# A change to a kernel

A Trainium2 kernel in raw Bass. Each change is traced through the code before it is run; then its result is given, and at the end why.

## The inputs

From the reference program:

~~~python
D_MODEL = 1024
BATCH = 1
SEQ = 512
DEPTH = 1
DEC_BATCH = 8
DEC_SEQ = 16
PAST_LEN = 256
CHUNK = 64
WINDOW = 128
N_BACK = WINDOW // CHUNK
ATTN_WIDTH = D_MODEL // 2
HEAD_DIM = 64
N_HEADS = ATTN_WIDTH // HEAD_DIM
N_KV_HEADS = 2
Q_PER_KV = N_HEADS // N_KV_HEADS
KV_WIDTH = N_KV_HEADS * HEAD_DIM
SSM_WIDTH = D_MODEL - ATTN_WIDTH
SSM_GROUP = 16
SSM_GROUPS = SSM_WIDTH // SSM_GROUP
SSM_STATE = 64
PROJ_WIDTH = ATTN_WIDTH + 2 * KV_WIDTH + SSM_WIDTH
N_EXPERT_GROUPS = 4
EXPERTS_PER_GROUP = 8
N_EXPERTS = N_EXPERT_GROUPS * EXPERTS_PER_GROUP
TOP_K = 2
D_EXPERT = D_MODEL // 2
EPS = 1e-6
NEG = -1e30
kernel_name = 'hymba_swa_sink_s5_hmoe_stream_step'
~~~

The reference program's inputs, by name, type and shape:

~~~text
x_prompt: float32 [1, 512, 1024]
x_sample: float32 [8, 16, 1024]
cache_k: float32 [1, 8, 128, 2, 64]
cache_v: float32 [1, 8, 128, 2, 64]
state_ssm_re: float32 [1, 8, 32, 64]
state_ssm_im: float32 [1, 8, 32, 64]
g_norm_mix: float32 [1, 1024]
w_in: float32 [1, 1024, 1280]
attn_sinks: float32 [1, 8]
ssm_a_re: float32 [1, 32, 64]
ssm_a_im: float32 [1, 32, 64]
ssm_log_dt: float32 [1, 32]
ssm_b_re: float32 [1, 32, 64, 16]
ssm_b_im: float32 [1, 32, 64, 16]
ssm_c_re: float32 [1, 32, 16, 64]
ssm_c_im: float32 [1, 32, 16, 64]
ssm_d: float32 [1, 512]
w_glu: float32 [1, 512, 512]
b_glu: float32 [1, 512]
g_attn_out: float32 [1, 512]
g_ssm_out: float32 [1, 512]
w_out: float32 [1, 1024, 1024]
g_norm_ffn: float32 [1, 1024]
w_router_group: float32 [1, 1024, 4]
b_router_group: float32 [1, 4]
w_router_expert: float32 [1, 1024, 32]
b_router_expert: float32 [1, 32]
w_exp_gate: float32 [1, 32, 1024, 512]
w_exp_up: float32 [1, 32, 1024, 512]
w_exp_down: float32 [1, 32, 512, 1024]
g_final: float32 [1024]
~~~

## The kernel

This version passes the check below. Parts that the changes do not touch are left out, as marked.

~~~python
from contextlib import ExitStack
import numpy as np
import concourse.bass as bass
from concourse import mybir
F32 = mybir.dt.float32
BF16 = mybir.dt.bfloat16
I32 = mybir.dt.int32
U32 = mybir.dt.uint32
ALU = mybir.AluOpType
ACT = mybir.ActivationFunctionType
AX = mybir.AxisListType
P = 128
D = 1024
SEQ = 512
NB, LS = 8, 16
TOK = SEQ + NB * LS
NT = TOK // P
KD = D // P
HD = 64
NKV, QPK = 2, 4
WIN = 128
NK = WIN + LS
G, GC, NS = 32, 16, 64
R = G // 2
T = 8
NC = TOK // T
NCP = SEQ // T
W = 512
GB = W // P
# ... lines 30 to 32 left out
TT = 64
KH = DE // P
# ... lines 35 to 41 stand in the diff
MAGIC = 1.5 * 2.0 ** 23
TWO_PI = (6.28125, 0.0019350051879882812, 3.019916050561733e-07)
def build(nc, a, o):
    with ExitStack() as ctx:
# ... lines 46 to 49 left out
        slot = [sb(f"slot{i}", [P, 12288]) for i in range(2)]
# ... lines 51 to 54 left out
        sum_w = slot[0][:, 0:4096].rearrange("p (r i m) -> p r i m", r=R, i=2)
        conv_w = slot[0][:, 4096:8192].rearrange("p (g m) -> p g m", g=G)
        out_tab = slot[0][:, 8192:12288].rearrange("p (r i t c) -> p r i t c", r=R, i=2, t=T)
        bp = conv_w.rearrange("p (r i) (s c) -> p r i s c", i=2, s=T)
        tab_tmp = [slot[0][:, 8192 + 2048 * i:10240 + 2048 * i] for i in range(2)]
        u_stage = slot[0][:, 0:2560].rearrange("p (b s n) -> p b s n", b=GB, s=T)
        rot_tmp = [slot[0][:, 1024 * i:1024 * i + 1024].rearrange("p (r n) -> p r n", r=R)
                   for i in range(3)]
        w_u = slot[1][:, 0:4096].rearrange("p (k n) -> p k n", k=KD)
        w_qkv = slot[1][:, 4096:10240].rearrange("p (k n) -> p k n", k=KD)
# ... lines 65 to 70 stand in the diff
        decay = slot[0][:, 3072:4096].rearrange("p (r n) -> p r n", r=R)
        x_t = reg_h.rearrange("p (k t) -> p k t", k=KD)
        spare = slot[0][:, 2560:3584]
        states = reg_h[:, 0:2560].rearrange("p (r i n) -> p r i n", r=R, i=2)
        mix_sq = reg_h[:, 0:2560].rearrange("p (b t) -> p b t", b=GB)
        dec_tmp = reg_h[:, 4608:5120].rearrange("p (i r b) -> p i r b", i=4, r=R)
        skip_tmp = reg_h[0:GC, 4608:5120].rearrange("p (g c) -> p g c", g=G)
        y_t = reg_h[:, 2560:5120].rearrange("p (b t) -> p b t", b=GB)
        mix_t = y_t
        roll = [reg_h[:, 2560 + 1024 * i:3584 + 1024 * i].rearrange("p (r n) -> p r n", r=R) for i in range(2)]
        x_sq = reg_x.rearrange("p (k t) -> p k t", k=KD)
        u_c = reg_x[:, 0:2560].rearrange("p (g n) -> p g n", g=G)
        y_g = reg_x[:, 0:2560].rearrange("p (b t) -> p b t", b=GB)
        attn_t = reg_x[:, 2560:5120].rearrange("p (h t) -> p h t", h=QPK)
        q_t = reg_f[:, 0:2560].rearrange("p (h t) -> p h t", h=QPK)
        kd_t = reg_f[:, 2560:3712].rearrange("p (b n) -> p b n", b=NB)
        v_old = reg_f[:, 3712:4736].rearrange("p (b n) -> p b n", b=NB)
        resid = reg_f.rearrange("p (i n) -> p i n", i=NT)
        k_t = sb("k_t", [P, TOK])
        kv_row = sb("kv_row", [P, NT, 256])
        sums = sb("sums", [P, 2, R, NC])
        sums_f = sums[:].rearrange("p i r n -> p (i r n)")
        v_t = sums_f[:, 1920:2560]
        v_new = sums[0:LS, 0].rearrange("p r n -> p (r n)")[:, 0:NB * P].rearrange("p (b n) -> p b n", b=NB)
        kv_f = kv_row[:].rearrange("p i n -> p (i n)")
        rstd_row = sb("rstd_row", [P, TOK])
        probs = sb("probs", [P, 2, 1024])
# ... lines 98 to 103 stand in the diff
        a_re, a_im = tables[:, 0:R], tables[:, R:2 * R]
        ssm_b, ssm_c = [tables[:, 2 * R + 2 * R * GC * n:2 * R + 2 * R * GC * (n + 1)]
                        .rearrange("p (i r c) -> p i r c", i=2, r=R) for n in range(2)]
        av_sqr = tables[:, 2 * R:2 * R + 512]
        h0 = tables[:, 2 * R + 4 * R * GC:TABLES].rearrange("p (i r b) -> p i r b", i=2, r=R)
        bbar = sb("bbar", [P, 2, R, GC])
        bbar_f = bbar[:].rearrange("p i r c -> p (i r c)")
        pw = sb("pw", [P, 2, T, R])
        prep = sb("prep", [P, 32, R])
        h_last = sb("h_last", [P, 2, R])
        h_dec = sb("h_dec", [P, 2, R, NB])
# ... lines 115 to 117 left out
        before = sb("before", [P, P])
# ... lines 119 to 125 left out
        skip = sb("skip", [GC, G])
# ... lines 127 to 130 left out
        stat = sb("stat", [P, 8, NT])
# ... lines 132 to 134 left out
        both, place, le_m = [kv_f[:, 640 + 160 * n:800 + 160 * n].rearrange("p (i e) -> p i e", i=NT)
                             for n in range(3)]
# ... lines 137 to 165 left out
        gate_m = [slot[0][:, 0:4096], slot[1][:, 0:4096], band[:, 4096:8192], band[:, 0:4096]]
        up_m = [slot[0][:, 4096:8192], slot[1][:, 4096:8192], band[:, 8192:12288]]
        down_m = [slot[0][:, 8192:12288], slot[1][:, 8192:12288], band[:, 12288:16384]]
        gate_w, up_w = [halves(x) for x in gate_m], [halves(x) for x in up_m]
        down_w = [[x[:, D * k:D * k + D] for k in range(KH)] for x in down_m]
        pp = [ctx.enter_context(nc.psum_tensor(f"pair{i}", [P, 2, 512], F32)) for i in range(4)]
# ... lines 172 to 182 left out
        got = [slot[0][:, 2048 * i:2048 * i + 2048].rearrange("p (k n) -> p k n", k=2) for i in range(NT)]
        fin = [slot[1][:, 1024 * i:1024 * i + 1024] for i in range(NT)]
        u_scr = nc.dram_tensor("u_scr", [W, T, NC], F32).ap()
        y_scr = nc.dram_tensor("y_scr", [W, T, NC], F32).ap()
# ... lines 187 to 189 left out
        names = """
            in_cols in_tables in_small in_x0 in_x1 in_x2 in_x3 in_w_u in_w_k in_w_qkv in_w_att in_attn in_resid in_rows
            out_w
            y_kept y_shift decay_used streams_ready hf_kept idx_ps idx_ready y_moved row_in gu_half sg_half h_half ht_half htc_half hid_seen row_asked
# ... lines 194 to 208 stand in the diff
        got_in = [s[f"got{i}"] for i in range(NT)]
        def logits(i):
            return pp[3][:, 1, 256:256 + NR] if i == 2 else pp[3][:, 0, NR * i:NR * i + NR]
        block = ctx.enter_context(nc.Block())
        def tiles_of(eng, e):
            first = eng.value_load(first_i[0:1, bass.ds(e, 1)], min_val=0, max_val=TILES_MAX - 1)
            end = eng.value_load(first_i[0:1, bass.ds(e + 1, 1)], min_val=1, max_val=TILES_MAX)
            return first, end
        gate_v, up_v, down_v = a["w_exp_gate"], a["w_exp_up"], a["w_exp_down"]
        @block.sync
        def _(sp):
# ... lines 220 to 229 left out
            sp.dma_start(v_old, a["cache_v"].rearrange("b k n -> k b n")).then_inc(s["in_attn"], 16)
            sp.wait_ge(s["proj_ps"], 6)
            sp.dma_start(w_att, a["w_out"][:, 0:GB]).then_inc(s["in_w_att"], 16)
            for b in range(GB):
                sp.wait_ge(s["u_out"], b + 1)
                sp.dma_start(u_scr[b * P:(b + 1) * P], u_stage[:, b]).then_inc(s["u_stored"], 16)
            sp.wait_ge(s["u_stored"], 16 * GB)
            sp.wait_ge(s["rstd_ps"], 1)
            us = u_scr.rearrange("(g c) s n -> s c g n", c=GC)
            for t in range(T):
                sp.dma_start(u_c[GC * t:GC * t + GC], us[t]).then_inc(s["u_in"], 16)
            sp.wait_ge(s["kv_out"], 3)
            for n, name in enumerate(("k", "v")):
                sp.dma_start(o[f"new_{name}_prompt"], kv_row[:, NT - 2, P * n:P * n + P])\
                    .then_inc(s["cache_out"], 16)
                for b in range(NB):
                    sp.dma_start(o[f"new_{name}_sample"][b, WIN - LS:WIN, :],
                                 kv_row[LS * b:LS * b + LS, NT - 1, P * n:P * n + P]).then_inc(s["cache_out"], 16)
                sp.dma_start(o[f"new_{name}_sample"][:, 0:WIN - LS, :], a[f"cache_{name}"][:, LS:WIN, :])\
# ... lines 249 to 251 left out
            for t in range(T):
                sp.dma_start(conv_w[GC * t:GC * t + GC, :, GC * t:P], kern[0:GC, :, 0:P - GC * t])\
                    .then_inc(s["conv_in"], 16)
            rows_of = lambda x: x.rearrange("(i p) n -> p i n", p=P)
            sp.wait_ge(s["sc_ps"], 16)
            sp.wait_ge(s["streams_ready"], 1)
            sp.dma_start(resid[:, 0:2], rows_of(a["x_rows"])[:, 0:2]).then_inc(s["in_resid"], 16)
            sp.wait_ge(s["conv_in"], 16 * T)
            sp.dma_start(w_ssm, a["w_out"][:, GB:KD]).then_inc(s["out_w"], 16)
            sp.wait_ge(s["states_done"], 3)
# ... lines 262 to 273 stand in the diff
                sp.dma_start(gate_m[g], gate_v[e]).then_inc(gate_in[g], 16)
            def load_up(q, e):
                sp.dma_start(up_m[q], up_v[e]).then_inc(up_in[q], 16)
# ... lines 277 to 283 stand in the diff
            sp.wait_ge(s["av_ps"], NT)
            sp.dma_start(resid[:, 2:NT], rows_of(a["x_rows"])[:, 2:NT]).then_inc(s["in_resid"], 16)
            sp.dma_start(w_r, a["w_router"].rearrange("(p k) n -> p k n", k=KD)).then_inc(s["in_rows"], 16)
# ... lines 287 to 292 stand in the diff
            load_up(1, 1)
            for i in range(NT - 1):
                sp.wait_ge(s["op_out"], NT + i + 1)
                sp.dma_start(rows_of(resid_scr)[:, i], resid[:, i, :]).then_inc(s["resid_kept"], 16)
                sp.wait_ge(s["ffn_done"], i + 1)
                sp.dma_start(hf_rows[i], hf[i]).then_inc(s["hf_kept"], 16)
            sp.wait_ge(s["op_ps"], 2 * NT)
            load_gate(1, 1)
            load_gate(2, 2)
            sp.wait_ge(s["op_out"], 2 * NT)
            sp.dma_start(rows_of(resid_scr)[:, NT - 1], resid[:, NT - 1, :]).then_inc(s["resid_kept"], 16)
# ... lines 304 to 312 left out
            load_gate(3, 3)
            sp.wait_ge(s["pos_done"], 1)
            def load_expert(n, e, more):
# ... lines 316 to 318 left out
                if more:
                    load_gate((n + 1) % 4, e + 1)
# ... lines 321 to 330 left out
            sp.dma_start(resid, rows_of(resid_scr)).then_inc(s["resid_back"], 16)
# ... lines 332 to 340 left out
            sp.wait_ge(s["cache_out"], 16 * 2 * (NB + 2))
        @block.gpsimd
        def _(pool):
# ... lines 344 to 386 left out
            pool.sem_inc(s["pow_ready"], 1)
# ... lines 388 to 415 left out
            for n in range(1, GB):
                pool.wait_ge(s["mixsq_done"], n + 1)
# ... lines 418 to 436 left out
            with pool.Fori(0, NE) as e:
                first, end = tiles_of(pool, e)
                pool.wait_ge(s["base_step"], e + first + 1)
# ... lines 440 to 487 left out
        def _(pe):
# ... lines 489 to 518 left out
            def chunk_sums(h):
# ... lines 520 to 522 left out
                for j in range(4):
                    r = 4 * q + j
                    for m in range(2):
                        ins = pe.matmul(pp[2][HD * m:HD * m + HD, i, NC * j:NC * j + NC],
                                        sum_w[:, r, i, HD * m:HD * m + HD], u_c[:, 2 * r + m, :],
                                        start=True, stop=True)
                ins.then_inc(s["sum_ps"], 1)
            def kernels(q):
                if q >= 1:
                    pe.wait_ge(s["kern_out"], 2 * q)
                for j in range(4):
                    r = 4 * q + j
                    for table, out in ((ssm_c, slice(P * j, P * j + GC)), (None, slice(P * j + GC, P * j + P))):
                        for i in range(2):
                            for m in range(2):
                                rows = slice(HD * m, HD * m + HD)
                                right = out_tab[rows, r, i, 0:T - 1, :] if table is None else table[rows, i, r, :]
                                ins = pe.matmul(pp[2][0:GC, m, out], bbar[rows, i, r, :], right,
                                                start=i == 0, stop=i == 1)
# ... lines 542 to 552 stand in the diff
                        for m in range(2):
                            rows = slice(HD * m, HD * m + HD)
                            ins = pe.matmul(out[m], out_tab[rows, r, i].rearrange("p t c -> p (t c)"),
# ... lines 556 to 561 stand in the diff
                    ins = pe.transpose(pp[3][:, n // 4, P * (n % 4):P * (n % 4) + P], x[:, P * i:P * i + P], ident[:])
                ins.then_inc(s["kv_ps"], 1)
            def scores(n):
# ... lines 565 to 571 left out
                for h in range(2):
                    for v in range(NKV):
                        rows = slice(HD * v, HD * v + HD)
                        ins = pe.matmul(sc[:, 2 * v + h, lo:256], q_t[rows, 2 * hp + h, P * m:P * m + P],
                                        k_t[rows, P * (m - 1) + lo:P * (m + 1)], start=True, stop=True)
                        if h == 1:
                            ins.then_inc(s["sc_ps"], 1)
            def turn_probs(n):
# ... lines 580 to 582 left out
                if n >= 1:
                    pe.wait_ge(s["pt_out"], n)
                pr = soft[n % 3].rearrange("p (h n) -> p h n", h=QPK)
                for kt in range(0 if m else 1, 2):
                    for h in range(QPK):
                        ins = pe.transpose(pp[1][:, kt, P * h:P * h + P], pr[:, h, P * kt:P * kt + P], ident[:])
                ins.then_inc(s["pt_ps"], 1)
            def weighted(m):
                pe.wait_ge(s["pt_out"], 2 * m + 2)
                if m >= 1:
                    pe.wait_ge(s["attn_done"], m)
                first = 0 if m else 1
                for kt in range(first, 2):
                    for v in range(NKV):
                        ins = pe.matmul(pp[3][HD * v:HD * v + HD, 0, :],
                                        kv_row[:, m - 1 + kt, P + HD * v:P + HD * v + HD],
                                        turned[kt][:, 512 * v:512 * v + 512], start=kt == first, stop=kt == 1)
                ins.then_inc(s["av_ps"], 1)
            def squares(m):
                pe.wait_ge(s["av_sq"], m + 1)
                if m == NT - 1:
                    pe.wait_ge(s["rs_done"], 1)
                sq = rstd_row if m == NT - 1 else av_sqr
                for h in range(QPK):
# ... lines 607 to 624 stand in the diff
            pe.matmul(pp[2][:, 0, :], ones[:], x_sq[:, 0, 0:SEQ], start=True, stop=True)
            pe.matmul(pp[2][:, 1, 0:P], ones[:], x_sq[:, 0, SEQ:TOK], start=True, stop=True).then_inc(s["rstd_ps"], 1)
# ... lines 627 to 633 left out
            for n in range(8):
                if n < 3:
                    project(7 + n)
                elif n == 3:
                    for q in range(4):
                        turn_bp(q)
                elif n == 4:
                    pe.wait_ge(s["bp_out"], 8)
                    pe.wait_ge(s["u_in"], 16 * T)
                    for h in range(8):
                        chunk_sums(h)
                elif n < 7:
# ... lines 646 to 661 left out
            pe.wait_ge(s["attn_done"], 2)
            pe.wait_ge(s["sc_read"], 8)
            pe.wait_ge(s["pt_out"], 8)
            for t in range(2):
                for n in range(2):
                    out_project(t, n)
            pe.wait_ge(s["conv_in"], 16 * T)
            pe.wait_ge(s["kern_out"], 8)
            pe.wait_ge(s["states_done"], 3)
            for q in range(4):
# ... lines 672 to 713 stand in the diff
            for n in range(GB):
                if n == 1:
                    squares(NT - 1)
                if n >= 2:
                    pe.wait_ge(s["sig_done"], n - 1)
                for k in range(GB):
                    if n == 0:
                        pe.wait_ge(s["gelu_done"], k + 1)
                    pe.matmul(pp[n % 2][:, 0, :], w_glu[:, k, P * n:P * n + P], y_g[:, k, 0:512],
                              start=k == 0, stop=k == GB - 1)
                    ins = pe.matmul(pp[n % 2][:, 1, 0:P], w_glu[:, k, P * n:P * n + P], y_g[:, k, 512:TOK],
                                    start=k == 0, stop=k == GB - 1)
                ins.then_inc(s["glu_ps"], 1)
            def router_turn(i):
                pe.wait_ge(s["op_out"], NT + i + 1)
                if i >= 1:
                    pe.wait_ge(s["xf_out"], i)
                for k in range(KD):
                    ins = pe.transpose(pp[0][:, k // 4, P * (k % 4):P * (k % 4) + P], resid[:, i, k:D:KD],
                                       ident[:])
                ins.then_inc(s["xf_tr"], 1)
            def router(i):
                pe.wait_ge(s["xf_out"], i + 1)
                xf = probs[:, i % 2].rearrange("p (k t) -> p k t", k=KD)
                if i == 0:
                    pe.wait_ge(s["w_r_done"], 1)
                elif i == 3:
                    pe.wait_ge(s["lg_read"], 1)
                to = logits(i)
                for k in range(KD):
# ... lines 744 to 760 stand in the diff
                                        ones[:, 0:1], start=True, stop=True)
                    ins.then_inc(s["ssq_ps"], 1)
# ... lines 763 to 793 left out
            def expert(n, e, rounds):
                g, q, e_n = n % 4, n % 3, n
                gates, loads = rounds * 3 + (n // 4 + 1), rounds * 4 + (n // 3 + 1)
                first, end = tiles_of(pe, e)
# ... lines 798 to 838 left out
            pe.wait_ge(s["diag_done"], 1)
# ... lines 840 to 844 left out
            for n, i in enumerate(by_pe):
# ... lines 846 to 850 left out
                ins.then_inc(s["summed"], 1)
        @block.scalar
        def _(act):
# ... lines 854 to 874 left out
            def bp_copy(h):
                act.wait_ge(s["bp_tr"], h + 1)
                act.copy(sum_w[:, 2 * h:2 * h + 2], pp[2][:, h % 2, :].rearrange("p (r i m) -> p r i m", r=2, i=2))\
                    .then_inc(s["bp_out"], 1)
            def sum_copy(h):
                q, i = h // 2, h % 2
                act.wait_ge(s["sum_ps"], h + 1)
                act.copy(sums[:, i, 4 * q:4 * q + 4, :],
                         pp[2][:, i, 0:4 * NC].rearrange("p (r n) -> p r n", r=4)).then_inc(s["sum_out"], 1)
            kv = kern[0:GC].rearrange("p (r m) n -> p r m n", m=2)
            def kern_copy(h):
                q, m = h // 2, h % 2
                act.wait_ge(s["kern_ps"], h + 1)
                act.copy(kv[:, 4 * q:4 * q + 4, m, :],
                         pp[2][0:GC, m, :].rearrange("p (r n) -> p r n", r=4)).then_inc(s["kern_out"], 1)
            uv = u_c.rearrange("p (r m) n -> p r m n", m=2)
            def ssm_copy(h):
# ... lines 892 to 898 stand in the diff
                for h in range(rows):
                    dst, x = src(h)
# ... lines 901 to 903 left out
            def pt_copy(n):
                act.wait_ge(s["pt_ps"], n + 1)
                if n < 8:
                    for kt in range(0 if n >= 2 else 1, 2):
                        ins = act.copy(turned[kt].rearrange("p (v u n) -> p v u n", v=2, u=2)[:, :, n % 2],
                                       pp[1][:, kt, :].rearrange("p (v n) -> p v n", v=2))
# ... lines 910 to 917 stand in the diff
                return lambda h: (pr[:, h, lo:256], pr[:, h, lo:256])
            def stream(j):
                pr = soft[(8 + j) % 3][:, 0:3 * NK].rearrange("p (b n) -> p b n", b=3)
                sc = pp[0][:, j % 2, 0:3 * NK].rearrange("p (b n) -> p b n", b=3)
                return lambda b: (pr[:, b, :], sc[:, b, :])
            def square_out(m):
                act.wait_ge(s["av_ps"], m + 1)
# ... lines 925 to 927 left out
            def rs_root(n, part):
                act.wait_ge(s["rs_done"], n + 1)
                act.activation(part, part, ACT.Sqrt).then_inc(s["rs_act"], 1)
            exps(0, QPK, unit(0))
            exps(1, QPK, unit(1))
            for n in range(8):
                if n == 3:
                    act.wait_ge(s["u_stored"], 16 * GB)
                    act.wait_ge(s["rot_done"], 1)
                    for h in range(8):
                        bp_copy(h)
                elif n == 4:
                    for h in range(8):
                        sum_copy(h)
                elif 5 <= n < 7:
# ... lines 943 to 948 left out
                    square_out(n // 2)
# ... lines 950 to 970 stand in the diff
            for n in range(GB):
                act.wait_ge(s["glu_ps"], n + 1)
                act.activation(mix_sq[:, n, 0:512], pp[n % 2][:, 0, :], ACT.Sigmoid, bias=b_glu[:, n:n + 1])
                act.activation(mix_sq[:, n, 512:TOK], pp[n % 2][:, 1, 0:P], ACT.Sigmoid, bias=b_glu[:, n:n + 1])\
                    .then_inc(s["sig_done"], 1)
# ... lines 976 to 981 stand in the diff
                act.activation(stat[:, 4, i:i + 1], stat[:, 4, i:i + 1], ACT.Sqrt).then_inc(s["ffn_sqrt"], 1)
            for i in range(NT):
                act.wait_ge(s["op_out"], NT + i + 1)
                act.activation(sums_f[:, 0:D], resid[:, i, :], ACT.Square, accum_out=stat[:, 3, i:i + 1])\
# ... lines 986 to 991 left out
                act.copy(probs[:, i % 2], pp[0][:].rearrange("p b n -> p (b n)")).then_inc(s["xf_out"], 1)
# ... lines 993 to 1003 left out
            with act.Fori(0, NE) as e:
                first, end = tiles_of(act, e)
                with act.Fori(first, end) as w:
# ... lines 1007 to 1011 left out
                    act.copy(hid_t[:, 0:2], htp[0].rearrange("p (k t) -> p k t", k=2)).then_inc(s["htc_half"], 1)
                    act.wait_ge(s["ht_ready"], w + 1)
                    act.copy(hid_t[:, 2:4], htp[1].rearrange("p (k t) -> p k t", k=2)).then_inc(s["ht_copied"], 1)
                    act.wait_ge(s["y_ready"], w + 1)
                    act.wait_ge(s["y_kept"], 16 * w + 48)
                    act.copy(y_out, yp).then_inc(s["y_copied"], 1)
            for i in range(NT):
                if i in by_pe:
                    act.wait_ge(s["summed"], i // 2 + 1)
                else:
                    act.wait_ge(s["fin_sq"], i // 2 + 1)
                act.activation(fin[i], by_pe[i] if i in by_pe else resid[:, i, :], ACT.Square, accum_out=stat[:, 5, i:i + 1])\
                    .then_inc(s["fin_ss"], 1)
                act.wait_ge(s["fin_ms"], i + 1)
                act.activation(stat[:, 6, i:i + 1], stat[:, 6, i:i + 1], ACT.Sqrt).then_inc(s["fin_sqrt"], 1)
        @block.vector
        def _(dve):
# ... lines 1029 to 1033 left out
            tt, ts, stt = dve.tensor_tensor, dve.tensor_scalar, dve.scalar_tensor_tensor
# ... lines 1035 to 1061 left out
            ins.then_inc(s["sq_sum"], 1)
# ... lines 1063 to 1078 left out
            def proj_out(n):
                dve.wait_ge(s["proj_ps"], n + 1)
                t = pp[n % 2] if n < 6 else pp[2]
                if n >= 6:
# ... lines 1083 to 1085 left out
                    tt(out[:, NCP:NC, :], t[:, 1, 0:P].rearrange("p (n s) -> p n s", s=T),
                       rstd_row[:, SEQ:TOK].rearrange("p (n s) -> p n s", s=T), ALU.mult).then_inc(s["u_out"], 1)
# ... lines 1088 to 1134 left out
            def step_table(i):
                t1, t2 = [x[:, 0:R * (T - 1) * GC].rearrange("p (r s c) -> p r s c", r=R, s=T - 1) for x in tab_tmp]
                pr, pi = [pw[:, n, 1:T, :].rearrange("p s r -> p r s").unsqueeze(3).to_broadcast([P, R, T - 1, GC])
# ... lines 1138 to 1148 left out
            def rotations(first, end):
                re, im = rot
                if first == 0:
                    step(dve.memset(re[:, :, 0:1], 1.0))
                    step(dve.memset(im[:, :, 0:1], 0.0))
                    dve.wait_ge(s["pow_ready"], 1)
# ... lines 1155 to 1220 left out
            def before_exp(n, rows, src, sink):
# ... lines 1222 to 1230 left out
                ts(neg, m, -1.0, None, ALU.mult).then_inc(s["neg_done"], 1)
# ... lines 1232 to 1239 left out
            def masked(n):
                m, hp = n // 2, n % 2
                lo = 0 if m else P
                pr = soft[n % 3].rearrange("p (h n) -> p h n", h=QPK)[:, :, lo:256]
                sc = pp[0][:].rearrange("p b (h n) -> p (b h) n", h=2)[:, :, lo:256]
                dve.wait_ge(s["sc_ps"], 2 * n + 2)
                if n >= 3:
                    dve.wait_ge(s["pt_ps"], n - 2)
                tt(pr, sc, mask[:, lo:256].unsqueeze(1).to_broadcast([P, QPK, 256 - lo]), ALU.add)\
                    .then_inc(s["sc_read"], 1)
                dve.wait_ge(s["sc_read"], n + 1)
                before_exp(n, QPK, pr, sink_row[:].rearrange("p (v u h) -> p v u h", v=2, u=2)[:, :, hp])
            def unit_out(n):
                lo = 0 if n >= 2 else P
                pr = soft[n % 3].rearrange("p (h n) -> p h n", h=QPK)
                after_exp(n, QPK, lambda h: pr[:, h, lo:256])
            def attn_out(m):
# ... lines 1257 to 1262 left out
                else:
                    for h in range(QPK):
                        ins = ts(attn_t[:, h, SEQ:TOK].rearrange("p (b t) -> p b t", b=NB),
                           src.rearrange("p (b h t) -> p b h t", b=NB, h=QPK)[:, :, h, :],
                           g_attn[:, h:h + 1], None, ALU.mult)
                ins.then_inc(s["attn_done"], 1)
            def group_norm(n, part, sums_of):
                dve.wait_ge(s["ssq_ps"], (NT - 1, NT, NT + 1)[n])
                ts(part, sums_of, 1.0 / W, EPS, ALU.mult, ALU.add).then_inc(s["rs_done"], 1)
                dve.wait_ge(s["rs_act"], n + 1)
# ... lines 1273 to 1280 stand in the diff
            kv_rows()
            proj_out(6)
            masked(1)
            rotations(0, 4)
            for n in range(8):
# ... lines 1286 to 1292 left out
                if n == 1:
                    rotations(4, 6)
                    dve.sem_inc(s["rot_done"], 1)
                elif n in (3, 4):
# ... lines 1297 to 1299 left out
                elif n == 6:
# ... lines 1301 to 1303 left out
            group_norm(0, stat[:, 1, 0:NT - 1], pp[3][:, 1, 0:NT - 1])
            dve.wait_ge(s["in_resid"], 16)
            op_out(0)
            op_out(1)
            def stream_in(j):
                nb = min(3, NB - 3 * j)
                n = 8 + j
                dve.wait_ge(s["sc_ps"], n + 9)
                sc = pp[0][:, j % 2, 0:nb * NK].rearrange("p (b n) -> p b n", b=nb)
                dve.wait_ge(s["pt_ps"], n - 2)
                before_exp(n, nb, sc, None)
            def stream_out(j):
                pr = soft[(8 + j) % 3][:, 0:3 * NK].rearrange("p (b n) -> p b n", b=3)
                after_exp(8 + j, min(3, NB - 3 * j), lambda b: pr[:, b, :])
            stream_in(0)
            stream_in(1)
            stream_out(0)
            stream_in(2)
# ... lines 1322 to 1328 stand in the diff
            for n in range(GB):
                dve.wait_ge(s["sig_done"], n + 1)
                tt(mix_t[:, n, :].rearrange("p (n t) -> p t n", t=T), y_g[:, n, :].rearrange("p (t n) -> p t n", t=T),
# ... lines 1332 to 1337 stand in the diff
                ts(stat[:, 4, i:i + 1], stat[:, 3, i:i + 1], 1.0 / D, EPS, ALU.mult, ALU.add).then_inc(s["ffn_ms"], 1)
                dve.wait_ge(s["ffn_sqrt"], i + 1)
                step(dve.reciprocal(stat[:, 4, i:i + 1], stat[:, 4, i:i + 1]))
                if i == NT - 1:
# ... lines 1342 to 1348 stand in the diff
            def route(lo, hi):
                r, n = slice(lo, hi), hi - lo
                bc = lambda x, m: x.unsqueeze(2).to_broadcast([P, n, m])
                dve.wait_ge(s["lg_ps"], hi)
                for i in range(lo, hi):
                    ins = stt(logit[:, i], logits(i), stat[:, 4, i:i + 1], b_r[:], ALU.mult, ALU.add)
                ins.then_inc(s["lg_read"], 1)
                dve.wait_ge(s["lg_read"], {0: 1, 2: 2, 3: 3}[lo])
# ... lines 1357 to 1382 left out
                step(stt(chosen, rt[:, 0, r].unsqueeze(1).to_broadcast([P, 2, n]), float(EPG), chosen,
# ... lines 1384 to 1389 left out
                for i in range(lo, hi):
                    ins = tt(tiles_before[:, i + 1], tiles_before[:, i], both[:, i], ALU.add)
                    if i < NT - 1:
# ... lines 1393 to 1403 stand in the diff
                        route(2, 3)
                    ffn_norm(i)
# ... lines 1406 to 1410 left out
            step(stt(place, pl, 1.0, both, ALU.add, ALU.mult))
            step(ts(place_e[:, :, 0].rearrange("p e i -> p i e"), place, -1.0, None, ALU.add))
            step(dve.tensor_copy(place_e[:, :, 1].rearrange("p e i -> p i e"), pair[:, 1]))
            def selection(place_of):
                tt(sel, iota_t[:].unsqueeze(1).to_broadcast([P, NT, P]),
                   place_of[:, 0].unsqueeze(2).to_broadcast([P, NT, P]), ALU.is_equal)
                stt(tok_id[:, :, 2], place_of[:, 1], 2.0, tok_4[:], ALU.mult, ALU.add).then_inc(s["sel_ready"], 1)
# ... lines 1418 to 1455 left out
            with dve.Fori(0, NE) as e:
                first, end = tiles_of(dve, e)
# ... lines 1458 to 1474 left out
            def mean_square(i):
                dve.wait_ge(s["fin_ss"], i + 1)
                ts(stat[:, 6, i:i + 1], stat[:, 5, i:i + 1], 1.0 / D, EPS, ALU.mult, ALU.add).then_inc(s["fin_ms"], 1)
# ... lines 1478 to 1485 left out
            ins.then_inc(s["diag_done"], 1)
# ... lines 1487 to 1563 left out
~~~

## The check

Each version is built for the chip and then run in the instruction-level simulator with its race detector on. The run must end, and the outputs must be finite and agree with the reference within bounds. A version can fail by a data race, a semaphore race, a deadlock, NaN or inf, wrong values, a read of memory that it has not written, or a refusal by the build. The simulator fills memory that was never written with NaN and refuses most reads of bytes that still belong to an earlier tile. The race detector takes semaphore waits and drains, with what follows from them, as order. Queue order serves between TensorE's matmuls and transposes, except in the row-tile case below; on another engine it does not order a compute instruction's write after an earlier compute instruction's read, whatever the distance. It also counts as data races, when nothing orders them, two engines on one PSUM bank and 32-partition quadrant, reads included; two matmuls from different row tiles of one tiling mode into one bank and quadrant; and two Pool instructions in which different Q7 cores both read or both write the same 16 partitions, the cores being counted from each operand's start partition. A wait on an engine's compute instruction covers its earlier compute instructions. Most reads of SBUF or PSUM bytes last written under another tensor's name are refused, padding included.

## Change 1, to the kernel above

~~~diff
--- before.py
+++ after.py
@@ -35,7 +35,8 @@
 TILES_MAX = 2 * TOK // TT + NE
 EPS = 1e-6
 SCALE = HD ** -0.5
-OP_PAIR = (0, 1, 2, 0, 2, 1, 2, 1, 2, 1)
+OP_PAIR = (0, 1, 1, 2, 2, 1, 2, 1, 2, 1)
+TILE2_AT = (3, 4, 6, 8, 10, 12, 13, 15)
 TABLES = 2 * R + 4 * R * GC + 2 * R * NB
 MASKED = -1e30
 NO_ROW = 4096.0
@@ -65,6 +66,7 @@
         w_att = slot[1][:, 4096:8192].rearrange("p (k n) -> p k n", k=GB)
         w_ssm = slot[1][:, 0:4096].rearrange("p (k n) -> p k n", k=GB)
         w_glu = slot[1][:, 8192:10240].rearrange("p (k n) -> p k n", k=GB)
+        held = slot[0][:, 0:1024]
         rot = [slot[1][:, 8192 + 1024 * i:9216 + 1024 * i].rearrange("p (r n) -> p r n", r=R)
                for i in range(2)]
         kern = slot[1][:, 0:4096].rearrange("p (g m) -> p g m", g=G)
@@ -98,6 +100,7 @@
         soft = [probs[:, 0], probs[:, 1], slot[1][:, 10240:11264]]
         probs_t = band[:, 15360:16384]
         turned = [probs_t, slot[1][:, 11264:12288]]
+        late = [turned[0], turned[1], turned[0]]
         bp_buf = sb("bp_buf", [P, 1024])
         q_z = bp_buf[:].rearrange("p (b v h t) -> p b v h t", b=NB, v=NKV, h=QPK)
         tables = sb("tables", [P, TABLES])
@@ -194,15 +197,16 @@
             const_done dve_step pool_step sq_done rstd_ps rstd_act rstd_done xg_done proj_ps proj_out
             kv_ps kv_out u_out u_stored u_in prep_act prep_dve bbar_done bp_ready bp_tr bp_out
             out_tab_done kern_ps kern_out conv_zero kern_done conv_in sum_ps sum_out states_done y_ps
-            y_out_done y_stored y_in gelu_done glu_ps sig_done mix_done mixsq_done sc_ps neg_done
+            y_out_done gelu_done glu_ps sig_done mix_done mixsq_done sc_ps neg_done
             exp_done norm_done pt_ps pt_out av_ps av_sq attn_done attn_z vnew_in states_out cache_out
             ssq_ps rs_act rs_done op_ps op_out ffn_sq ffn_done xf_tr xf_out lg_ps lg_out route_act
             pair_done place_ps pos_done mixsum_done weighed resid_kept resid_back down_part sel_ready
             xt_ready xt_copied gu_ready sg_ready h_ready ht_ready ht_copied y_ready
             y_copied fin_out fin_sq fin_ms fin_sqrt fin_done sc_read base_step place_ready rows_done
-            pow_ready ffn_ms ffn_sqrt fin_ss diag_done summed sq_sum rot_done w_r_done lg_read""".split()
+            pow_ready ffn_ms ffn_sqrt fin_ss diag_done summed sq_sum rot_done w_r_done lg_read held_done""".split()
         names += [f"{n}_in{q}" for n, held in (("gate", 4), ("up", 3), ("down", 3)) for q in range(held)]
         names += [f"got{i}" for i in range(NT)]
+        names += [f"y_stored{q}" for q in range(4)] + [f"y_in{q}" for q in range(4)]
         s = {n: sem(n) for n in names}
         gate_in, up_in, down_in = [[s[f"{n}_in{q}"] for q in range(held)]
                                    for n, held in (("gate", 4), ("up", 3), ("down", 3))]
@@ -262,12 +266,19 @@
             sp.dma_start(w_glu, a["w_glu"].rearrange("(k p) n -> p k n", p=P)).then_inc(s["out_w"], 16)
             for b in range(NB):
                 sp.dma_start(v_new[:, b, :], kv_row[LS * b:LS * b + LS, NT - 1, P:256]).then_inc(s["vnew_in"], 16)
-            sp.wait_ge(s["y_out_done"], 8)
             ys = y_scr.rearrange("(g c) t n -> t c g n", c=GC)
-            for t in range(T):
-                sp.dma_start(ys[t], u_c[GC * t:GC * t + GC]).then_inc(s["y_stored"], 16)
-            sp.wait_ge(s["y_stored"], 16 * T)
-            sp.dma_start(y_t, y_scr.rearrange("(b p) t n -> p b (t n)", p=P)).then_inc(s["y_in"], 16)
+            y_rows_of = y_scr.rearrange("(b p) t n -> p b (t n)", p=P)
+            def y_back(q):
+                sp.wait_ge(s[f"y_stored{q}"], 16 * T)
+                sp.dma_start(y_t[:, q], y_rows_of[:, q]).then_inc(s[f"y_in{q}"], 16)
+            for q in range(4):
+                sp.wait_ge(s["y_out_done"], 2 * q + 2)
+                for t in range(T):
+                    sp.dma_start(ys[t][:, 8 * q:8 * q + 8], u_c[GC * t:GC * t + GC, 8 * q:8 * q + 8])\
+                        .then_inc(s[f"y_stored{q}"], 16)
+                if q >= 1:
+                    y_back(q - 1)
+            y_back(3)
             sp.dma_start(o["state_prompt"], h_last[:]).then_inc(s["states_out"], 16)
             sp.dma_start(o["state_sample"], h_dec[:]).then_inc(s["states_out"], 16)
             def load_gate(g, e):
@@ -277,7 +288,6 @@
             def load_down(q, e):
                 sp.dma_start(down_m[q], down_v[e]).then_inc(down_in[q], 16)
             sp.wait_ge(s["y_ps"], 8)
-            load_gate(0, 0)
             load_up(0, 0)
             load_down(0, 0)
             hf_rows = hf_scr.rearrange("(i p h) n -> i p (h n)", p=P, h=2)
@@ -287,6 +297,8 @@
             sp.dma_start(gf[:], a["g_norm_ffn"].rearrange("o (p k) -> (o p) k", k=KD)).then_inc(s["in_rows"], 16)
             sp.dma_start(g_ffn[:], a["g_norm_ffn"].to_broadcast((P, D))).then_inc(s["in_rows"], 16)
             sp.dma_start(g_fin[:], a["g_final"].to_broadcast((P, D))).then_inc(s["in_rows"], 16)
+            sp.wait_ge(s["op_out"], 4)
+            load_gate(0, 0)
             sp.wait_ge(s["glu_ps"], GB)
             sp.dma_start(down_m[1][:, 0:2048], down_v[1][:, 0:2048]).then_inc(s["down_part"], 16)
             sp.wait_ge(s["op_ps"], NT)
@@ -542,11 +554,13 @@
                                 if j == 3 and table is None and i == 1:
                                     ins.then_inc(s["kern_ps"], 1)
             def ssm_out(q):
-                if q >= 1:
-                    pe.wait_ge(s["y_out_done"], 2 * q)
+                if q == 1:
+                    pe.wait_ge(s["op_out"], 1)
+                elif q >= 2:
+                    pe.wait_ge(s["y_out_done"], 2 * (q - 1))
                 for j in range(4):
                     r = 4 * q + j
-                    out = [pp[2][:, m, NC * j:NC * j + NC] for m in range(2)]
+                    out = [pp[2 - 2 * (q % 2)][:, m, NC * j:NC * j + NC] for m in range(2)]
                     for m in range(2):
                         pe.matmul(out[m], conv_w[:, 2 * r + m, :], u_c[:, 2 * r + m, :], start=True, stop=False)
                     for i in range(2):
@@ -556,6 +570,9 @@
                                             states[rows, r, i, :], start=False, stop=i == 1)
                             if j == 3 and i == 1:
                                 ins.then_inc(s["y_ps"], 1)
+                    if r in TILE2_AT:
+                        d = TILE2_AT.index(r)
+                        out_step(2, d // 4, d % 4)
             def turn_kv():
                 pe.wait_ge(s["proj_out"], 6)
                 for n, (x, i) in enumerate([(v_t, i) for i in range(NT)] + [(k_t, NT - 2), (k_t, NT - 1)]):
@@ -607,18 +624,28 @@
                     ins = pe.matmul(pp[3][:, 1, m:m + 1], sq[:, P * h:P * h + P], ones[:, 0:1],
                                     start=h == 0, stop=h == QPK - 1)
                 ins.then_inc(s["ssq_ps"], 1)
-            def out_project(t, n):
+            def out_step(t, n, k):
                 i, m = t % NT, t // NT
                 left = (attn_t, mix_t)[m]
-                if n == 0 and t >= 2:
-                    earlier = [u + 1 for u in range(t) if OP_PAIR[u] == OP_PAIR[t]]
-                    if earlier:
-                        pe.wait_ge(s["op_out"], earlier[-1])
+                if n == 0 and k == 0:
+                    if t == 2:
+                        pe.wait_ge(s["op_out"], 2)
+                        pe.wait_ge(s["attn_done"], 3)
+                    elif t == 3:
+                        pe.wait_ge(s["y_out_done"], 6)
+                        pe.wait_ge(s["attn_done"], 4)
+                    elif t == 4:
+                        pe.wait_ge(s["op_out"], 4)
+                        pe.wait_ge(s["attn_done"], NT)
+                    elif t >= 6:
+                        pe.wait_ge(s["op_out"], t - 1)
+                ins = pe.matmul(pp[OP_PAIR[t]][:, n, :], left[:, k, P * i:P * i + P],
+                                (w_att, w_ssm)[m][:, k, 512 * n:512 * n + 512], start=k == 0, stop=k == GB - 1)
+                if n == 1 and k == GB - 1:
+                    ins.then_inc(s["op_ps"], 1)
+            def out_project(t, n):
                 for k in range(GB):
-                    ins = pe.matmul(pp[OP_PAIR[t]][:, n, :], left[:, k, P * i:P * i + P],
-                                    (w_att, w_ssm)[m][:, k, 512 * n:512 * n + 512], start=k == 0, stop=k == GB - 1)
-                if n == 1:
-                    ins.then_inc(s["op_ps"], 1)
+                    out_step(t, n, k)
             pe.wait_ge(s["in_w_k"], 16)
             project(0)
             pe.wait_ge(s["sq_sum"], 1)
@@ -672,42 +699,59 @@
                 ssm_out(q)
             pe.wait_ge(s["streams_ready"], 1)
             pe.wait_ge(s["in_attn"], 32)
-            pe.wait_ge(s["op_out"], 2)
-            for j in range(3):
-                bs = range(3 * j, min(3 * j + 3, NB))
-                if j == 2:
+            def sample_scores(j):
+                if j == 0:
                     pe.wait_ge(s["y_out_done"], 8)
-                    out_project(2, 0)
+                elif j == 2:
                     pe.wait_ge(s["exp_done"], 9)
-                for b in bs:
+                for b in range(3 * j, min(3 * j + 3, NB)):
                     ins = pe.matmul(pp[0][:, j % 2, NK * (b - 3 * j):NK * (b - 3 * j) + NK],
                                     q_z[:, b].rearrange("p v h t -> p (v h t)"), kd_t[:, b, :], start=True, stop=True)
                 ins.then_inc(s["sc_ps"], 1)
-            for j in range(3):
-                bs = range(3 * j, min(3 * j + 3, NB))
+            def sample_turn(j):
                 n = 8 + j
+                if j == 0:
+                    pe.wait_ge(s["held_done"], 1)
                 pe.wait_ge(s["norm_done"], n + 1)
                 pe.wait_ge(s["pt_out"], n)
-                pr = soft[(8 + j) % 3][:, 0:3 * NK].rearrange("p (b n) -> p b n", b=3)
-                for b in bs:
+                pr = soft[n % 3][:, 0:3 * NK].rearrange("p (b n) -> p b n", b=3)
+                for b in range(3 * j, min(3 * j + 3, NB)):
                     c = P * (b - 3 * j)
                     pe.transpose(pp[1][:, 0, c:c + P], pr[:, b - 3 * j, 0:WIN], ident[:])
                     ins = pe.transpose(pp[1][0:LS, 1, c:c + P], pr[:, b - 3 * j, WIN:NK], ident[:])
                 ins.then_inc(s["pt_ps"], 1)
-                if j == 1:
-                    out_project(2, 1)
-                pe.wait_ge(s["pt_out"], n + 1)
+            def sample_weighted(j):
+                pe.wait_ge(s["pt_out"], 9 + j)
                 if j == 0:
                     pe.wait_ge(s["attn_done"], NT - 1)
                     pe.wait_ge(s["vnew_in"], 16 * NB)
-                for b in bs:
+                for b in range(3 * j, min(3 * j + 3, NB)):
                     for v in range(NKV):
                         c = P * (b - 3 * j) + HD * v
                         t = pp[3][HD * v:HD * v + HD, 0, HD * b:HD * b + HD]
-                        pe.matmul(t, v_old[:, b, HD * v:HD * v + HD], probs_t[:, c:c + HD], start=True, stop=False)
-                        ins = pe.matmul(t, v_new[:, b, HD * v:HD * v + HD], probs_t[0:LS, 512 + c:512 + c + HD],
+                        pe.matmul(t, v_old[:, b, HD * v:HD * v + HD], late[j][:, c:c + HD], start=True, stop=False)
+                        ins = pe.matmul(t, v_new[:, b, HD * v:HD * v + HD], late[j][0:LS, 512 + c:512 + c + HD],
                                         start=False, stop=True)
-            ins.then_inc(s["av_ps"], 1)
+                if j == 2:
+                    ins.then_inc(s["av_ps"], 1)
+            def tile_3(first, end):
+                for d in range(first, end):
+                    out_step(3, d // 4, d % 4)
+            tile_3(0, 1)
+            sample_scores(0)
+            sample_scores(1)
+            tile_3(1, 4)
+            sample_scores(2)
+            tile_3(4, 5)
+            sample_turn(0)
+            tile_3(5, 6)
+            sample_turn(1)
+            sample_weighted(0)
+            tile_3(6, 7)
+            sample_turn(2)
+            sample_weighted(1)
+            tile_3(7, 8)
+            sample_weighted(2)
             pe.wait_ge(s["out_w"], 32)
             pe.wait_ge(s["exp_done"], 11)
             pe.wait_ge(s["pt_out"], 11)
@@ -744,17 +788,16 @@
                     ins = pe.matmul(to, xf[:, k, :], w_r[:, k, :],
                                     start=k == 0, stop=k == KD - 1)
                 ins.then_inc(s["lg_ps"], 1)
-            for t in range(3, 2 * NT):
+            for t in range(4, 2 * NT):
                 i = t - NT
-                if t == 3:
-                    pe.wait_ge(s["sig_done"], GB - 1)
                 if i == 0:
                     pe.wait_ge(s["weighed"], GB)
                 out_project(t, 0)
                 if i >= 2:
                     router(i - 2)
                 out_project(t, 1)
-                if t == 3:
+                if t == 4:
+                    pe.wait_ge(s["rs_done"], 2)
                     pe.wait_ge(s["mixsum_done"], 1)
                     for j in range(NT):
                         ins = pe.matmul(pp[3][:, 1, NT + j:NT + j + 1], mix_sq[:, 0, P * j:P * j + P],
@@ -892,7 +935,8 @@
                 q, m = h // 2, h % 2
                 act.wait_ge(s["y_ps"], h + 1)
                 act.copy(uv[:, 4 * q:4 * q + 4, m, :],
-                         pp[2][:, m, 0:4 * NC].rearrange("p (r n) -> p r n", r=4)).then_inc(s["y_out_done"], 1)
+                         pp[2 - 2 * (q % 2)][:, m, 0:4 * NC].rearrange("p (r n) -> p r n", r=4))\
+                    .then_inc(s["y_out_done"], 1)
             def exps(n, rows, src):
                 act.wait_ge(s["neg_done"], n + 1)
                 act.activation(sm[:, n % 3, 4, 0:rows], sm[:, n % 3, 4, 0:rows], ACT.Exp)
@@ -910,8 +954,8 @@
                     ins.then_inc(s["pt_out"], 1)
                 else:
                     w = P * min(3, NB - 3 * (n - 8))
-                    act.copy(probs_t[:, 0:w], pp[1][:, 0, 0:w])
-                    act.copy(probs_t[0:LS, 512:512 + w], pp[1][0:LS, 1, 0:w]).then_inc(s["pt_out"], 1)
+                    act.copy(late[n - 8][:, 0:w], pp[1][:, 0, 0:w])
+                    act.copy(late[n - 8][0:LS, 512:512 + w], pp[1][0:LS, 1, 0:w]).then_inc(s["pt_out"], 1)
             def unit(n):
                 lo = 0 if n >= 2 else P
                 pr = soft[n % 3].rearrange("p (h n) -> p h n", h=QPK)
@@ -950,21 +994,22 @@
             rs_root(0, stat[:, 1, 0:NT - 1])
             for h in range(8):
                 ssm_copy(h)
+            act.wait_ge(s["op_ps"], 3)
+            act.copy(held, pp[1][:].rearrange("p b n -> p (b n)")).then_inc(s["held_done"], 1)
             for j in range(3):
                 exps(8 + j, min(3, NB - 3 * j), stream(j))
                 if j == 1:
                     pt_copy(8)
             pt_copy(9)
             pt_copy(10)
-            act.wait_ge(s["y_in"], 16)
             for b in range(GB):
+                act.wait_ge(s[f"y_in{b}"], 16)
                 act.activation(y_g[:, b], y_t[:, b], ACT.Gelu_apprx_tanh).then_inc(s["gelu_done"], 1)
             act.wait_ge(s["av_ps"], NT)
             act.wait_ge(s["ssq_ps"], NT - 1)
             act.activation(rstd_row[:, 0:512].rearrange("p (h b t) -> p b h t", h=QPK, b=NB),
                            pp[3][:, 0, :].rearrange("p (b h t) -> p b h t", b=NB, h=QPK), ACT.Square)\
                 .then_inc(s["av_sq"], 1)
-            rs_root(1, stat[:, 1, NT - 1:NT])
             def mix_square(n):
                 act.wait_ge(s["mix_done"], n + 1)
                 act.activation(mix_sq[:, n, :], mix_t[:, n, :], ACT.Square).then_inc(s["mixsq_done"], 1)
@@ -976,6 +1021,7 @@
                 if n >= 1:
                     mix_square(n - 1)
             mix_square(GB - 1)
+            rs_root(1, stat[:, 1, NT - 1:NT])
             rs_root(2, stat[:, 2, :])
             def ffn_root(i):
                 act.wait_ge(s["ffn_ms"], i + 1)
@@ -1273,8 +1319,11 @@
                 step(dve.reciprocal(part, part))
             def op_out(t):
                 i, m = t % NT, t // NT
-                dve.wait_ge(s["op_ps"], t + 1)
-                stt(resid[:, i, :], pp[OP_PAIR[t]][:].rearrange("p b n -> p (b n)"), stat[:, 1 + m, i:i + 1],
+                if t == 2:
+                    dve.wait_ge(s["held_done"], 1)
+                else:
+                    dve.wait_ge(s["op_ps"], t + 1)
+                stt(resid[:, i, :], held if t == 2 else pp[OP_PAIR[t]][:].rearrange("p b n -> p (b n)"), stat[:, 1 + m, i:i + 1],
                     resid[:, i, :], ALU.mult, ALU.add).then_inc(s["op_out"], 1)
             dve.wait_ge(s["in_small"], 48)
             masked(0)
@@ -1322,7 +1371,6 @@
             stream_out(1)
             stream_out(2)
             attn_out(NT - 1)
-            group_norm(1, stat[:, 1, NT - 1:NT], pp[3][:, 1, NT - 1:NT])
             def weigh(n):
                 dve.wait_ge(s["mixsq_done"], n + 1)
                 ts(mix_t[:, n, :], mix_t[:, n, :], g_ssm[:, n:n + 1], None, ALU.mult).then_inc(s["weighed"], 1)
@@ -1332,6 +1380,10 @@
                    mix_sq[:, n, :].rearrange("p (t n) -> p t n", t=T), ALU.mult).then_inc(s["mix_done"], 1)
                 if n >= 1:
                     weigh(n - 1)
+                if n == 1:
+                    dve.wait_ge(s["in_resid"], 32)
+                if n in (1, 2):
+                    op_out(n + 1)
             weigh(GB - 1)
             def ffn_norm(i):
                 dve.wait_ge(s["ffn_sq"], i + 1)
@@ -1342,7 +1394,6 @@
                     dve.wait_ge(s["hf_kept"], 16 * (NT - 1))
                 stt(hf[i], resid[:, i, :], stat[:, 4, i:i + 1], g_ffn[:], ALU.mult, ALU.mult)\
                     .then_inc(s["ffn_done"], 1)
-            dve.wait_ge(s["in_resid"], 32)
             dve.wait_ge(s["in_rows"], 64)
             tt(w_r, w_r, gf[:].unsqueeze(2).to_broadcast([P, KD, NR]), ALU.mult).then_inc(s["w_r_done"], 1)
             dve.memset(tiles_before[:, 0], 0.0)
@@ -1393,11 +1444,12 @@
                         step(ins)
                 if hi == NT:
                     ins.then_inc(s["pair_done"], 1)
-            for t in range(2, 2 * NT):
+            group_norm(1, stat[:, 1, NT - 1:NT], pp[3][:, 1, NT - 1:NT])
+            for t in range(4, 2 * NT):
                 i, m = t % NT, t // NT
-                if t == 3:
+                op_out(t)
+                if t == 4:
                     group_norm(2, stat[:, 2, :], pp[3][:, 1, NT:2 * NT])
-                op_out(t)
                 if m == 1:
                     dve.wait_ge(s["op_out"], t + 1)
                     if i == NT - 1:
~~~

### Trace

1. Hunks in order.
- Constants: `OP_PAIR` becomes (0,1,1,2,2,1,2,1,2,1), and `TILE2_AT` is new.
- `held = slot[0][:, 0:1024]`; `late` = turned[0], turned[1], turned[0].
- Semaphores: `y_stored` and `y_in` become four each, and `held_done` is new.
- Sync: y goes out and back in quarters; `load_gate(0, 0)` moves behind `op_out` >= 4.
- PE: `ssm_out` alternates pp[2]/pp[0] and carries tile 2 (pp[1]); `out_step` gets new waits; the sample stages are split and interleaved with tile 3 (pp[2]); the late loop starts at t=4.
- ACT: `ssm_copy` banks, `late`, the `held` copy, gelu per quarter, `rs_root(1)` later.
- DVE: `op_out(2)` reads `held`; `op_out(2)` and `op_out(3)` enter the mix loop; `group_norm(1)` and `group_norm(2)` move.

2. Names. `for q in range(held)` reuses the name `held`, but only inside comprehensions, so the AP survives. Semaphores grow by seven; the printed lists hold under 200 names, against the 256 on the core, of which some are reserved. No new SBUF tensor is made.

3. pp[0] and pp[2] in `ssm_out`. q=0 writes pp[2] after `kern_out` >= 8. At r=3 `out_step(2, 0, 0)` waits `op_out` >= 2 and `attn_done` >= 3. q=1 writes pp[0], whose tile 0 was read by `op_out(0)`; `op_out` >= 1 closes that. q=2 waits `y_out_done` >= 2, so both banks of pp[2] from q=0 are copied. q=3 waits 4, for pp[0] from q=1. ACT uses the same index `2 - 2 * (q % 2)`. The half-row matmuls go row half m to bank m, so two row tiles do not share a bank.

4. Tile 2 in pp[1]. `op_out` >= 2 means tile 1 has been read; `pt_out` >= 8 was waited before. The eight entries of `TILE2_AT` give d=0..7: bank 0 with k=0..3, then bank 1. Could an interleaved start clear this group? The Trainium skill's PSUM page limits a clear to the bank and quadrants of the output, and ssm writes only pp[2] and pp[0]. d=7 at r=15 raises `op_ps` to 3.

5. Does PE now wait too early? `op_out` 2 needs `in_resid` 16, which Sync issues after `sc_ps` 16 and `streams_ready`, both before its y stores. It also needs `group_norm(0)`, with `rs_root(0)` standing before `ssm_copy` on ACT. The producer of `streams_ready` is left out; Sync already waits for it before loading w_ssm, and no printed line links it to y. `attn_done` 3 and 4: the printed DVE code after `group_norm(0)` calls only `attn_out(NT - 1)`, so the earlier calls precede it, in left-out lines. No cycle is found.

6. `held`. ACT writes slot 0 columns 0..1023 after `op_ps` >= 3. Earlier users: u_stage (ACT waited `u_stored`), sum_w (read by PE, covered by `op_ps`), rot_tmp (before `states_done` 3, which PE waited on, the closure the old gate load used through `y_ps`). PE also waited `op_out` 2, after the `streams_ready` chain. DVE reads after `held_done`. The next writer, `load_gate(0, 0)`, waits `op_out` >= 4, after `op_out(2)` and `op_out(3)`. pp[1] is rewritten by `sample_turn(0)` after `held_done`.

7. y in quarters. For q=0 the wait is `y_out_done` >= 2: groups 0..7 are r 0..3, both m. `ys[t][:, 8 * q:8 * q + 8]` is [16, 8, 80], rows 0..127 of y_scr, exactly block 0 of `y_rows_of`. q=3 is groups 24..31. `y_back(q)` waits 128 on its own semaphore, so no other increment can meet it.
Does the early y_t write hit live bytes? y_t[:, 0] is reg_h 2560..3199; states end at 2559. The rolls and dec_tmp lie in the range, but the old wait for 8 gave no ordering beyond `states_done` 3, which Sync itself waits. Closed on the same edge.
Gelu b writes y_g[:, b], the bytes of u_c groups 8b..8b+7; those stores ended before `y_in{b}`.

8. Tile 3 in pp[2]. d=0 waits `y_out_done` >= 6 (q=2 copied) and `attn_done` >= 4. Nothing else writes pp[2] until t=4, which waits `op_out` >= 4. w_att lives until `load_up(1, 1)` behind `op_ps` >= NT, reached at t=4.

9. Sample stages. `sample_scores(0)` waits `y_out_done` 8, clearing pp[0]; j=2 reuses bank 0 after `exp_done` 9. `sc_ps` reaches 17, 18, 19, matching n+9.
`sample_turn` n=8, 9, 10 waits `pt_out` n before rewriting pp[1]. `sample_weighted(j)` waits `pt_out` 9+j.
Does `pt_copy(10)` overwrite turned[0] while `sample_weighted(0)` reads it? It waits `pt_ps` 11, raised by `sample_turn(2)`, issued after `sample_weighted(0)`; TensorE matmuls complete in program order by the Trainium skill's tensor page, so the read is over. `pt_copy(9)` into turned[1] follows `weighted(3)` likewise.
Column extents: j=2 has w=256, with reads to 256; j=0 has 384, with reads to 384. The upper half of down_m[1] holds turned[1]; its loading line is left out, the printed part being only 0:2048.

10. Liveness. ACT order is ssm copies, held, exps(8), exps(9), pt_copy(8), exps(10), pt_copy(9), pt_copy(10). exps(10) needs `sample_scores(2)`, issued before `sample_turn(0)`. pt_copy(8) needs `sample_turn(0)`, which needs `stream_out(0)`, which needs `exp_done` 9. It progresses.
DVE at n=1 waits `in_resid` 32; Sync issues that load after `av_ps` NT and before its `op_out` 4 wait. `op_out(3)` at n=2 needs `op_ps` 4, raised before the glu matmuls. PE n=3 needs only `sig_done` 2.

11. Late tiles. t=4 (pp[2]): `op_out` 4, `attn_done` NT. t=5 (pp[1]) has no wait in `out_step`, which looks like a hole; glu n=3 used pp[1]. `weighed` >= GB follows mix_square(3), after the last sigmoid, so it closes. t=6 waits 5, which frees pp[2]; t=7 waits 6, which frees pp[1]; t=9 waits 8. The dropped `sig_done` wait guarded pp[0], now next used by `router_turn` behind `op_out` 6.

12. Norms. `group_norm(1)` reads pp[3] bank 1 late; PE writes that bank at t=4 only after `rs_done` >= 2. ACT runs `rs_root(1)` after mix_square(3), which depends on nothing in `group_norm(1)`. `op_out(4)` follows it, so stat[:, 1, 4] is ready. `group_norm(2)` after `op_out(4)` waits `ssq_ps` 6; PE issues those matmuls after raising `op_ps` to 5, with no wait on `op_out` 5. Its stepped instructions also cover the resid writes of t=0..4 before t=5 reads them. `in_resid` 32 is waited before `op_out(2)`, the first use of rows 2..4.

13. Forecast: no printed line leaves an access unordered or a wait unmet. The riskiest new access is the reuse of slot 0 by `held`, closed by `op_ps` >= 3 before it and `sp.wait_ge(s["op_out"], 4)` after it. The left-out lines (the turned[1] overlay, `streams_ready`) keep some doubt. The version is expected to pass.

Verdict before the run: it passes the check (chance of passing: 85 in 100).

### Result

The version passed the check. It also gave the right result on a Trainium2 chip.

## Why change 1 passed

A near version failed with a data race:

~~~text
PsumBankConflict: PSUM bank conflict (core 0): PE WRITE(pair3) and the earlier DVE READ(pair3) both use PSUM bank 7, partitions 0-31, and nothing orders them: the earlier instruction is DVE instruction #369 and engine PE is only synchronized with DVE instructions through #364.
Prior Instruction I-5374 : DVE TensorScalarPtr wait:S[ssq_ps]>=5 out=[dt.float32@stat_set+9:[[40, 128], [1, 1]]] in=[dt.float32@pair3_set+516:[[1024, 128], [1, 1]], 0.001953125, 0.000001] op0=AluOpType.mult reverse0=False op1=AluOpType.add reverse1=False apply_transpose=False is_tensor_scalar_addr=False is_scalar_tensor_tensor=False is_tensor_tensor_scan=False negate_second_output=False  update:S[rs_done]++1
[cut]
~~~

From that version to this one:

~~~diff
--- before.py
+++ after.py
@@ -798,4 +798,5 @@
                 out_project(t, 1)
                 if t == 4:
+                    pe.wait_ge(s["rs_done"], 2)
                     pe.wait_ge(s["mixsum_done"], 1)
                     for j in range(NT):
~~~

The change moves `group_norm(1)` on DVE from before the mix loop to just before `op_out(4)`. Its first instruction reads `pp[3][:, 1, NT - 1:NT]`, bank 1 of pair3, which is bank 7. At t == 4 PE writes `pp[3][:, 1, NT + j:NT + j + 1]` in that same bank.

Earlier the order came for free: `mixsum_done`, whose raising line is left out, seems by Pool's printed waits to depend on `mixsq_done`, hence on DVE's `mix_done`, which followed `group_norm(1)`. After the move that chain starts from DVE instructions before the read, so here `pe.wait_ge(s["rs_done"], 2)` replaces it. The read itself raises `rs_done`, so the wait covers it.

The near version lacks only this line. Its message names the DVE read with `wait:S[ssq_ps]>=5`, input `pair3_set+516` (bank 1, column 4) and scale 0.001953125 = 1/512: `group_norm(1)`. PE was synchronized with DVE only through #364, short of #369. The PE instruction is not identified; the t == 4 matmuls are the likely ones. The rule that two engines may not touch one bank and quadrant unordered, reads included, comes from the message and the Trainium skill's PSUM page.

The trace in hindsight. Step 12 decided it: it found that PE writes that bank "only after `rs_done` >= 2", the exact line missing from the near version, and showed that ACT's later `rs_root(1)` makes no cycle. Step 13 ranked the reuse of `held` as riskiest; the near run shows a fault at the norm instead, and no run shows one at `held`.

Step 5 left the producer of `streams_ready` unseen, and step 9 the line that loads the rest of `down_m[1]` over `turned[1]`. Step 7 relied on left-out lines for the last users of the rolls and `dec_tmp`. The pass settles these doubts for the simulator; on the chip, the run shows a right result only.

To carry over. When a PSUM read is moved later on one engine, check whether the semaphore chain that ordered the next engine's write to that bank still starts after the read, even if the columns differ. If it does not, look for a wait on an increment that the read itself raises.
